# A change to a kernel

A Trainium2 kernel in raw Bass. Each change is traced through the code before it is run; then its result is given, and at the end why.

## The inputs

From the reference program:

~~~python
D_MODEL = 1024
BATCH = 1
SEQ = 256
DEPTH = 1
POOL_WINDOWS = (2, 4, 8, 16)
POOL_GROUPS = 4
POOL_GROUP_DIM = 128
POOL_WIDTH = POOL_GROUPS * POOL_GROUP_DIM
ATTN_HEADS = 8
ATTN_HEAD_DIM = 128
ATTN_WIDTH = ATTN_HEADS * ATTN_HEAD_DIM
KV_DIM = ATTN_HEAD_DIM
IDX_HEADS = 4
IDX_DIM = 64
TOPK_MAX = 256
Q_BLOCK = 128
N_BUCKETS = 32
MAX_DISTANCE = 128
N_MEM = 256
MEM_HEADS = 4
MEM_HEAD_DIM = 128
MEM_WIDTH = MEM_HEADS * MEM_HEAD_DIM
D_FF = -(-8 * D_MODEL // (3 * 256)) * 256
EPS = 1e-6
IN_SPLITS = (POOL_WIDTH, ATTN_WIDTH, KV_DIM, KV_DIM, IDX_HEADS * IDX_DIM, IDX_DIM, IDX_HEADS, D_MODEL, D_MODEL)
IN_WIDTH = sum(IN_SPLITS)
DEPTH_2 = 2
N_A_LAYERS = DEPTH_2 // 2
N_B_LAYERS = DEPTH_2 - N_A_LAYERS
DN_ALPHA = (2.0 * DEPTH_2) ** 0.25
DN_BETA = (8.0 * DEPTH_2) ** -0.25
LN_EPS = 1e-5
FFN_DIM = int(math.ceil(8 * D_MODEL / 3 / 256)) * 256
SGU_HIDDEN = 4 * D_MODEL
SGU_HALF = SGU_HIDDEN // 2
SGU_GROUPS = 8
SGU_GROUP_DIM = SGU_HALF // SGU_GROUPS
def setup_inputs(seed=0):
    out = dict(first_inputs(seed))
    for name, value in second_inputs(seed + 1).items():
        if name != "x":
            out[name + "_2"] = value
    return out
def setup_inputs(seed=0):
    import zlib
    import numpy as np
    out = dict(_drawn_inputs(seed))
    spreads = {}
    factors = {'norm_mix_post': 3.62,
     'pool_scale': 3.472,
     'norm_mem_pre': 4.209,
     'norm_mem_kv': 2.9,
     'norm_mem_post': 4.056,
     'norm_ffn_pre': 3.812,
     'norm_ffn_post': 16.072,
     'rel_table_2': 4.115,
     'sgu_ln_g_2': 8.0,
     'sgu_ln_b_2': 51.23,
     'sgu_b_s_2': 4.786,
     'cmp_b1_2': 24.293}
    for name, (base, spread) in spreads.items():
        noise = np.random.default_rng([zlib.crc32(name.encode()), seed]).standard_normal(out[name].shape)
        drawn = base * np.exp(spread * noise) if base else spread * noise
        out[name] = jnp.asarray(drawn.astype(out[name].dtype))
    for name, factor in factors.items():
        out[name] = (out[name] * factor).astype(out[name].dtype)
    return out
~~~

## The kernel

This version passes the check below. Parts that the changes do not touch are left out, as marked.

~~~python
from contextlib import ExitStack
import numpy as np
import concourse.bass as bass
from concourse import mybir
F32 = mybir.dt.float32
F32R = mybir.dt.float32r
I32 = mybir.dt.int32
ALU = mybir.AluOpType
ACT = mybir.ActivationFunctionType
AX_X = mybir.AxisListType.X
P = 128
D = 1024
S = 256
KD = D // P
DFF = 2816
FC = 256
FSTEPS = DFF // FC
HEADS1, HEADS2 = 8, 16
NCMP = 15
# ... lines 20 to 28 left out
K_ID, K_HOT, K_TRI, K_ICNT, K_BLK, K_CMASK, K_REV, K_END = 0, 128, 640, 896, 960, 964, 996, 1124
# ... lines 30 to 45 left out
    for tb in range(2):
# ... lines 47 to 49 left out
def build(nc, A, out):
    ctx = ExitStack()
    with ctx:
        def sb(name, shape, dt=F32):
            return ctx.enter_context(nc.sbuf_tensor(name, shape, dt))
        def sem(name):
            return ctx.enter_context(nc.semaphore(name))
# ... lines 57 to 61 left out
        st_hi = sb("st_hi", [P, 16, S], F32R)
# ... lines 63 to 65 left out
        silu = sb("silu", [P, 2, FC])
        hidden = sb("hidden", [P, 2, FC])
        res = sb("res", [P, 2, D])
        tmp = sb("tmp", [P, 2, D])
        gb = sb("gb", [P, 2, D])
        con = sb("con", [P, K_END])
        vec = sb("vec", [P, V_END])
        table = sb("table", [P, P])
        sumsq = sb("sumsq", [P, 14])
        stats = sb("stats", [P, 2, 24])
        mv = sb("mv", [P, 2, 2])
# ... lines 77 to 88 stand in the diff
        reverse = con[:, K_REV:K_REV + P]
        def carve(start, *dims):
            n = int(np.prod(dims))
            a = big[:, start:start + n]
            if len(dims) == 2:
                return a.rearrange("p (a b) -> p a b", b=dims[1])
            if len(dims) == 3:
                return a.rearrange("p (a b c) -> p a b c", b=dims[1], c=dims[2])
            if len(dims) == 4:
                return a.rearrange("p (a b c d) -> p a b c d", b=dims[1], c=dims[2], d=dims[3])
            return a
        def view(ap, *dims):
            return bass.AP(ap.tensor, ap.offset, [list(ap.ap[0])] + [list(d) for d in dims])
# ... lines 102 to 131 left out
        bias2 = carve(0, HEADS2, S)
        shifted2 = carve(4096, HEADS2, S)
        q2 = carve(4096, HEADS2 // 2, S)
        k2 = carve(6144, 4, 2, S)
        probT2 = carve(8192, 2, 512)
        v2 = carve(9216, 2, 2, S)
# ... lines 138 to 146 stand in the diff
        cmp_gr = carve(13216, 2, 4, P)
        cmp_w2 = carve(14240, 2, 2, P)
        cmp_x = carve(14752, 2, 256)
        tmpf = tmp[:, :, :].rearrange("p a b -> p (a b)")
        cmp_p = tmpf[:, 0:1024].rearrange("p (x n) -> p x n", n=32)
        cmp_pT = tmpf[:, 1024:2048].rearrange("p (g t) -> p g t", g=4)
# ... lines 153 to 168 left out
        w_used = sem("w_used")
        bank_full = [sem(f"bank_full{b}") for b in range(8)]
        bank_read = [sem(f"bank_read{b}") for b in range(8)]
        hi_rounded = sem("hi_rounded")
# ... lines 173 to 183 left out
        exp_ready = sem("exp_ready")
        prob_ready = sem("prob_ready")
# ... lines 186 to 190 left out
        cmp_f_ready = sem("cmp_f_ready")
        cmp_gr_ready = sem("cmp_gr_ready")
# ... lines 193 to 199 stand in the diff
        pool_step = sem("pool_step")
        out_stored = sem("out_stored")
        unit_loads = []
        unit_len = []
        first = {}
# ... lines 205 to 208 left out
        def unit(w, k0, kt, c0, cols):
# ... lines 210 to 215 left out
        def columns_256(name, w, c0, n):
            first[name] = len(unit_loads)
            for j in range(n):
                unit(w, 0, KD, c0 + 256 * j, 256)
# ... lines 220 to 258 left out
        columns_256("v2", KV, 768, 1)
        columns_256("v2w", KV, 1280, 1)
        for slot in range(2):
            columns_256(("cin", slot), KV, 256 * slot, 1)
            first["cw1", slot] = len(unit_loads)
            for k0 in (0, 8):
                unit(A["cmp_w1_2"][slot], k0, 8, 0, 256)
# ... lines 266 to 274 stand in the diff
        GU = A["w_gate_up"]
        SWIGLU = [(GU[:, 0:DFF], GU[:, DFF:2 * DFF], A["w_down"])]
        for a, b in ((0, 0), (0, 1), (1, 0), (1, 1)):
            SWIGLU.append((A["ffn_w1_2"][a, b], A["ffn_w3_2"][a, b], A["ffn_w2_2"][a, b]))
        def at(base, i=0):
            return base + RING * i, base % RING, base // RING + i
        use = {}
# ... lines 282 to 286 left out
        def plan(key, bank, split=False, times=1, unit=None):
            use[key] = (bank, fills[bank])
            fills[bank] += times
            if unit is None:
                signal[key] = (bank_full[bank], signals[bank] + 1)
                signals[bank] += times
            else:
                signal[key] = (w_used, unit + 1)
            if split:
                plan_split(key, times)
        def plan_split(key, times=1):
# ... lines 298 to 303 left out
        def plan_st(name, tiles=KD):
# ... lines 305 to 389 left out
        plan("kc", 5)
        plan(("cg", 1), 0, unit=first["cw1", 1] + 1)
        plan_ffn(3)
        plan("k2", 4, unit=first["k2"])
# ... lines 394 to 414 stand in the diff
        plan_ffn(4)
        def bank(key):
            return ps[:, use[key][0], :]
        def full(key, i=0):
            s, n = signal[key]
            return s, n + i
        def read(key, i=0):
            b, n = use[key]
            return bank_read[b], n + 1 + i
        def is_full(key):
            return bank_full[use[key][0]], 1
        def is_read(key):
            return bank_read[use[key][0]], 1
# ... lines 428 to 452 left out
        ATT0 = {"self": 0, "mem": HEADS1, "nsa": HEADS1 + 4}
        block = ctx.enter_context(nc.Block())
        @block.sync
        def _(sp):
            for tb in range(2):
                sp.dma_start(res[:, tb, :], A["x"][0, tb * P:tb * P + P, :]).then_inc(x_loaded[tb], 16)
            sp.dma_start(ident, A["shape_consts"][:, K_ID:K_ID + P]).then_inc(ident_loaded, 16)
# ... lines 460 to 508 left out
        def _(pe):
            def room(key):
                b, n = use[key]
                if n:
                    pe.wait_ge(bank_read[b], n)
# ... lines 514 to 522 left out
            def features(u, tiles, k0=0, st=None):
                w = weights(u, KD, unit_len[u] // KD)
                for t, (c, o) in enumerate(tiles):
                    for k in range(KD):
                        if st is not None and t == 0 and k % 4 == 0:
                            wait_st(st, k // 4)
                        mm = product(o, [x[:, k, c:c + P] for x in w], [x[:, k0 + k, :] for x in (st_hi, st_lo)],
                                     k == 0, k == KD - 1)
                return mm
# ... lines 532 to 553 left out
            def wait_st(name, q):
                for tb in range(2):
                    pe.wait_ge(*read(("st", name, tb, q)))
# ... lines 557 to 646 left out
            def feature_pairs(name, n, k0=0, st=None):
                for j in range(n):
                    key = (name, j)
                    room(key)
                    features(first[name] + j, [(0, bank(key)[:, 0:S]), (P, bank(key)[:, S:2 * S])],
                             k0, st if j == 0 else None).then_inc(w_used, 1)
# ... lines 653 to 678 left out
            for t in range(HEADS1 + 3):
                h = t
                if h < HEADS1:
# ... lines 682 to 685 left out
                    L = bank(("L1", h))
# ... lines 687 to 690 left out
                if 0 <= h < HEADS1:
                    room(("T1", h))
                    pe.wait_ge(prob_ready, ATT0["self"] + h + 1)
                    T, pr = bank(("T1", h)), prob1[:, h % 3, :]
# ... lines 695 to 698 left out
                if 0 <= h < HEADS1:
                    room(("O1", h))
                    pe.wait_ge(*read(("T1", h)))
                    O, pT = bank(("O1", h)), probT1[:, h % 2, :]
# ... lines 703 to 879 left out
            def cmp_in(slot):
                key = ("cin", slot)
                room(key)
                features(first["cin", slot], [(0, bank(key)[:, 0:S]), (P, bank(key)[:, S:2 * S])]).then_inc(w_used, 1)
            def cmp_hidden(slot):
# ... lines 885 to 889 left out
                for half in range(2):
# ... lines 891 to 894 left out
                    mm.then_inc(w_used, 1)
            def cmp_turn(slot):
# ... lines 897 to 902 left out
                mm.then_inc(*is_full(key))
# ... lines 904 to 917 left out
            mm.then_inc(*is_full("kc"))
            cmp_hidden(1)
            swiglu(3)
            def keys2(name):
                room(name)
                features(first[name], [(0, bank(name)[:, 0:S]), (P, bank(name)[:, S:2 * S])]).then_inc(w_used, 1)
            keys2("k2")
            cmp_turn(1)
# ... lines 926 to 950 stand in the diff
                for f in range(2):
                    mm = pe.matmul(bank("vc")[:, g * 64:g * 64 + 64], cmp_gr[:, f, g, :],
                                   cmp_w2[:, 1, f, 0:64], start=f == 0, stop=f == 1)
            mm.then_inc(*is_full("vc"))
            pe.wait_ge(*read("g2"))
            room("g2T")
            for tb in range(2):
# ... lines 958 to 1031 stand in the diff
            chunked(first["o2"], 2, KD, lambda c, tb: ("y", "nsa", tb, c), tail=True, waits=heads2,
                    ahead=lambda: turn_st("ln4", res, 0, 0))
            swiglu(4, "ln4", res)
        @block.scalar
        def _(act):
            nxt = [0]
            chain = [0]
            def link(ins):
                chain[0] += 1
                ins.then_inc(act_step, 1)
                act.wait_ge(act_step, chain[0])
            def split(u, s, q, n=UNIT):
                act.wait_ge(raw_loaded[s], 32 * (q + 1))
                if not isinstance(u, int) or u >= RING:
                    act.wait_ge(w_used, u - 2)
                act.copy(whi[:, s, 0:n], raw[:, s, 0:n]).then_inc(whi_ready, 1)
            def upto(u):
                while nxt[0] <= min(u, UNITS - 1):
                    n = nxt[0]
                    split(*at(n), unit_len[n])
                    nxt[0] += 1
            def beside(u):
                upto(u + 2)
            def st_out(name, tb, tiles=KD, k0=0):
                for q in range(tiles // 4):
                    key = ("st", name, tb, q)
                    act.wait_ge(*full(key))
                    act.copy(st_hi[:, k0 + 4 * q:k0 + 4 * q + 4, tb * P:tb * P + P],
                             bank(key).rearrange("p (k t) -> p k t", k=4)).then_inc(hi_rounded, 1)
            def square(name, src, tb, junk):
                c = SQ[name, tb]
                act.activation(junk, src, ACT.Square, accum_out=sumsq[:, c:c + 1]).then_inc(sumsq_ready, 1)
# ... lines 1064 to 1132 left out
            for t in range(HEADS1 + 4):
# ... lines 1134 to 1137 left out
                if t < HEADS1:
                    b = t % 3
                    act.wait_ge(max_ready, ATT0["self"] + t + 1)
                    act.activation(prob1[:, b, 0:P], prob1[:, b, 0:P], ACT.Exp, bias=negmax[:, b, 0:1],
                                   accum_out=rowsum[:, b, 0:1])
                    act.activation(prob1[:, b, P:384], prob1[:, b, P:384], ACT.Exp, bias=negmax[:, b, 1:2],
                                   accum_out=rowsum[:, b, 1:2]).then_inc(exp_ready, 1)
# ... lines 1145 to 1315 left out
            def kv_out(name):
                br = int(name[-1] == "w")
                act.wait_ge(*full(name))
                act.copy(v2[:, :, br, :], bank(name).rearrange("p (a b) -> p a b", a=2)).then_inc(*is_read(name))
            def keys_out(name):
                br = int(name[-1] == "w")
                act.wait_ge(*full(name))
                for x in range(2):
                    for y in range(2):
                        mm = act.copy(k2[64 * x:64 * x + 64, y::2, br, :],
                                      bank(name)[64 * y:64 * y + 64, :].rearrange("p (a b) -> p a b", a=2))
                        if (x, y) != (1, 1):
                            link(mm)
                mm.then_inc(*is_read(name))
# ... lines 1330 to 1342 left out
            def cmp_round(slot):
                act.wait_ge(cmp_f_ready, 2 * slot + 1)
                fh = st_hi[:, 8:12, :].rearrange("p a b -> p (a b)")[:, 0:960]
                act.copy(fh, cmp_f[:, :, :].rearrange("p a b -> p (a b)")).then_inc(hi_rounded, 1)
            def cmp_hidden(slot):
                key = ("cg", slot)
                act.wait_ge(*full(key))
                act.copy(cmp_x[0:60, slot, :], bank(key)[0:60, 0:256]).then_inc(*is_read(key))
# ... lines 1351 to 1372 left out
            for j in range(4, 8):
                bias_out(("rev2", j), bias2[:, 2 * j:2 * j + 2, :])
            act.wait_ge(*full("kc"))
            act.copy(kc[:, :, :].rearrange("p a b -> p (a b)"), bank("kc")[:, 0:P]).then_inc(*is_read("kc"))
            beside(first["cw1", 1])
            beside(first["cw1", 1] + 1)
            cmp_hidden(1)
# ... lines 1380 to 1436 stand in the diff
            swiglu(4, "ln4")
        @block.vector
        def _(dve):
            nxt = [0]
            chain = [0]
            def link(ins):
                chain[0] += 1
                ins.then_inc(dve_step, 1)
                dve.wait_ge(dve_step, chain[0])
            def split(u, s, q, n=UNIT):
# ... lines 1447 to 1449 left out
                dve.tensor_tensor(wlo[:, s, 0:n], raw[:, s, 0:n], whi[:, s, 0:n].bitcast(F32),
                                  ALU.subtract).then_inc(wlo_ready, 1)
            def upto(u):
                while nxt[0] <= min(u, UNITS - 1):
                    n = nxt[0]
                    if n not in BY_POOL:
                        split(*at(n), unit_len[n])
                    nxt[0] += 1
            def beside(u):
                upto(u + 2)
            def st_out(name, tb, tiles=KD, k0=0, part=None):
                for q in range(tiles // 4):
# ... lines 1462 to 1464 left out
                    dve.wait_ge(hi_rounded, split_no[key] + 1)
                    hi, lo = (x[:, k0 + 4 * q:k0 + 4 * q + 4, tb * P:tb * P + P] for x in (st_hi, st_lo))
                    dve.tensor_tensor(lo, bank(key).rearrange("p (k t) -> p k t", k=4), hi.bitcast(F32),
                                      ALU.subtract).then_inc(*is_read(key))
# ... lines 1469 to 1474 left out
            def pre_norm(name, src, dst, tb):
                dve.wait_ge(gb_loaded[1], GB1[name])
                y = root(name, tb)
                for (h, a), (_, o) in zip(halves(src, tb), halves(dst, tb)):
                    dve.scalar_tensor_tensor(o, a, y, gb[:, 1, 512 * h:512 * h + 512], ALU.mult,
                                             ALU.mult).then_inc(xn_ready, 1)
            def post_norm_rms(n, name, tb):
                dve.wait_ge(gb_loaded[0], GB0[n])
                y = root(name, tb)
                for h, t in halves(tmp, tb):
                    key = ("y", n, tb, h)
                    dve.scalar_tensor_tensor(t, bank(key), y, gb[:, 0, 512 * h:512 * h + 512], ALU.mult,
                                             ALU.mult).then_inc(*is_read(key))
# ... lines 1488 to 1612 left out
            for t in range(HEADS1 + 4):
                if t < HEADS1:
                    b = t % 3
                    dve.wait_ge(*full(("L1", t)))
                    L = bank(("L1", t))
# ... lines 1618 to 1709 left out
            def swiglu(n):
# ... lines 1711 to 1716 left out
                def hidden_last(tb):
                    key = ("hid_last", n, tb)
                    dve.wait_ge(hi_rounded, split_no[key] + 1)
                    hi, lo = (x[:, 8:10, tb * P:tb * P + P] for x in (st_hi, st_lo))
# ... lines 1721 to 1782 left out
            def um_low(n):
                j = SGU_ORDER[n]
                dve.wait_ge(um_rounded, n + 1)
                hi, lo = (x[:, 2 * j:2 * j + 2, :] for x in (st_hi, st_lo))
# ... lines 1787 to 1823 left out
            def cmp_in(slot):
# ... lines 1825 to 1827 left out
                dve.tensor_tensor(view(cmp_f[:, 0, 0:1], (60, 16), (15, 4), (1, 15)),
                                  view(e[:, 0, 0:1], (1, 16), (P, 4), (8, 15)),
                                  view(pe_vec, (1, 16), (0, 4), (0, 15)), ALU.add).then_inc(cmp_f_ready, 1)
                fh, fl = (x[:, 8:12, :].rearrange("p a b -> p (a b)")[:, 0:960] for x in (st_hi, st_lo))
                dve.wait_ge(hi_rounded, split_no["cf", slot] + 1)
                dve.tensor_tensor(fl, cmp_f[:, :, :].rearrange("p a b -> p (a b)"), fh.bitcast(F32),
                                  ALU.subtract).then_inc(cmp_f_ready, 1)
# ... lines 1835 to 1846 left out
            beside(first["k2"])
            st_out("ln3", 0, k0=8)
            st_out("ln3", 1, k0=8)
            beside(first["k2w"])
            for j in range(4, 8):
                dve.wait_ge(*read(("rev2", j)))
# ... lines 1853 to 1920 stand in the diff
            for tb in range(2):
                sum_out("nsa", tb, 0, False)
            upto(first["ffn", 4])
            post_norm_ln("nsa", "ln4", False, early=True)
# ... lines 1925 to 1927 left out
        def _(pool):
            chain = [0]
            def link(ins):
                chain[0] += 1
                ins.then_inc(pool_step, 1)
                pool.wait_ge(pool_step, chain[0])
# ... lines 1934 to 1945 left out
            def split(u):
# ... lines 1947 to 1950 left out
                pool.tensor_tensor(wlo[:, s, 0:n], raw[:, s, 0:n], whi[:, s, 0:n].bitcast(F32),
                                   ALU.subtract).then_inc(wlo_ready, 1)
# ... lines 1953 to 1963 left out
            pool.dma_start(table[0:32, HEADS1:HEADS1 + HEADS2], A["rel_table_2"]).then_inc(table_loaded, 16)
# ... lines 1965 to 2044 left out
            pool.dma_start(shifted2[:, :, :], bass.AP(bias_rows, HEADS1 * 512,
                                                      [[1, P], [512, HEADS2], [1, S]])).then_inc(bias2_loaded, 16)
# ... lines 2047 to 2052 left out
            pool.memset(cmp_g[:, :, :, :], 0.0).then_inc(zeros_ready, 1)
            layer_norm(("ffn", 2), first["v2"])
            load_norm(3)
# ... lines 2056 to 2081 stand in the diff
            load_norm(5)
            for tb in range(2):
                var_root(("ffn", 4), tb)
_MATRICES = ["x", "mem", "norm_mix_pre", "norm_mem_kv", "norm_mem_pre", "norm_ffn_pre", "norm_mix_post", "w_in", "pool_w", "w_proj_pool", "w_proj_attn", "rel_bias_table",
             "w_out", "norm_mem_post", "w_q_mem", "w_kv_mem", "w_o_mem", "norm_ffn_post", "w_gate_up", "w_down",
             "rel_table_2", "ln_g_2", "ln_b_2", "ffn_w1_2", "ffn_w3_2", "ffn_w2_2", "sgu_w_in_2", "sgu_ln_g_2",
             "sgu_ln_b_2", "sgu_w_s_2", "sgu_w_out_2", "kv_w_2", "cmp_w1_2", "cmp_w2_2", "nsa_w_qg_2", "nsa_w_o_2"]
def _columns(v):
    return np.ascontiguousarray(np.asarray(v).reshape(-1, P).T)
def kernel(**inputs):
# ... lines 2092 to 2095 left out
    parts = [_columns(inputs["pool_scale"])]
# ... lines 2097 to 2101 left out
    A = {name: nc.dram_tensor(f"in_{name}", a.shape, mybir.dt.from_np(a.dtype), kind="ExternalInput").ap()
         for name, a in arrays.items()}
# ... lines 2104 to 2107 left out
~~~

## The check

Each version is built for the chip and then run in the instruction-level simulator with its race detector on. The run must end, and the outputs must be finite and agree with the reference within bounds. A version can fail by a data race, a semaphore race, a deadlock, NaN or inf, wrong values, a read of memory that it has not written, or a refusal by the build. The simulator fills memory that was never written with NaN and refuses most reads of bytes that still belong to an earlier tile. The race detector takes semaphore waits and drains, with what follows from them, as order. Queue order serves between TensorE's matmuls and transposes, except in the row-tile case below; on another engine it does not order a compute instruction's write after an earlier compute instruction's read, whatever the distance. It also counts as data races, when nothing orders them, two engines on one PSUM bank and 32-partition quadrant, reads included; two matmuls from different row tiles of one tiling mode into one bank and quadrant; and two Pool instructions in which different Q7 cores both read or both write the same 16 partitions, the cores being counted from each operand's start partition. A wait on an engine's compute instruction covers its earlier compute instructions. Most reads of SBUF or PSUM bytes last written under another tensor's name are refused, padding included.

## Change 1, to the kernel above

~~~diff
--- before.py
+++ after.py
@@ -77,12 +77,12 @@
         meansq = sb("meansq", [P, 48])
         rstd = sb("rstd", [P, 48])
         top8 = sb("top8", [P, 8])
-        rowmax = sb("rowmax", [P, 4, 4])
+        rowmax = sb("rowmax", [P, 6, 4])
         negmax = sb("negmax", [P, 3, 4])
-        rowsum = sb("rowsum", [P, 4, 4])
-        factor = sb("factor", [P, 4, 4])
+        rowsum = sb("rowsum", [P, 6, 4])
+        factor = sb("factor", [P, 6, 4])
         cmp_stat = sb("cmp_stat", [P, 3, 32])
-        big = sb("big", [P, 16000])
+        big = sb("big", [P, 16384])
         ps = ctx.enter_context(nc.psum_tensor("ps", [P, 8, 512], F32))
         bias_rows = nc.dram_tensor("bias_rows", [P, 512], F32)
         ident = con[:, K_ID:K_ID + P]
@@ -138,9 +138,9 @@
         kc = carve(10240, 4, 32)
         vc = carve(10368, 4, 4, 64)
         gate2 = carve(11392, 2, 48)
-        prob2 = carve(11488, 4, 768)
-        probT2b = carve(14560, 2, 256)
-        gateT2 = carve(15072, S)
+        prob2 = carve(11488, 6, 768)
+        probT2b = hidden
+        gateT2 = silu[:, 0, :]
         cmp_e = carve(11488, 4, P)
         cmp_f = carve(12000, 16, 60)
         cmp_g = carve(12960, 2, 4, 32)
@@ -193,7 +193,9 @@
         cmp_exp_in = sem("cmp_exp_in")
         cmp_exp_out = sem("cmp_exp_out")
         cmp_sum_ready = sem("cmp_sum_ready")
-        sums_inverted = sem("sums_inverted")
+        factor_ready = sem("factor_ready")
+        even_scored = sem("even_scored")
+        prob_end_ready = sem("prob_end_ready")
         cmp_p_ready = sem("cmp_p_ready")
         act_step = sem("act_step")
         dve_step = sem("dve_step")
@@ -266,9 +268,9 @@
         swiglu_units(3)
         columns_256("k2", KV, 512, 1)
         columns_256("k2w", KV, 1024, 1)
-        columns_256("q2", A["nsa_w_qg_2"][0], 0, 4)
         first["g2"] = len(unit_loads)
         unit(A["nsa_w_qg_2"][0], 0, KD, D, 48)
+        columns_256("q2", A["nsa_w_qg_2"][0], 0, 4)
         chunks_512("o2", A["nsa_w_o_2"][0], 0, 2, KD)
         swiglu_units(4)
         UNITS = len(unit_loads)
@@ -394,21 +396,25 @@
         plan(("cgT", 1), 6)
         plan("k2w", 5, unit=first["k2w"])
         plan_st("ln3")
+        plan("g2", 0, unit=first["g2"])
+        plan("vc", 7)
+        plan("g2T", 6)
         for j in range(4):
-            plan(("q2", j), j, unit=first["q2"] + j)
-        plan(("Lc", 0), 5)
-        plan(("Lc", 1), 7)
-        plan("g2", 4, unit=first["g2"])
-        plan("vc", 6)
-        plan("g2T", 4)
+            plan(("q2", j), 3, unit=first["q2"] + j)
+        plan(("Lc", 0, 0), 4)
+        plan(("Lc", 0, 1), 5)
         plan(("Tc", 0), 6)
-        plan(("Tc", 1), 7)
-        for h in range(HEADS2):
-            plan(("L2", h, 0), 2 * (h % 2))
-            plan(("L2", h, 1), 2 * (h % 2) + 1)
-            plan(("T2", h), 6 + h % 2)
+        plan(("Lc", 1, 0), 3)
+        plan(("Tc", 1), 3)
         for i in range(HEADS2 // 2):
+            plan(("L2a", i), 0)
+            plan(("L2", 2 * i), 1)
+            plan(("L2", 2 * i + 1), 2)
+            plan(("T2", 2 * i), 6)
+            plan(("T2", 2 * i + 1), 7)
             plan(("T2b", i), 5)
+            if i == 0:
+                plan(("Lc", 1, 1), 5)
             plan(("O2", i), 4, split=True)
         plan_y("nsa", first["o2"], 2)
         plan_st("ln4")
@@ -926,25 +932,107 @@
             keys2("k2w")
             for tb in range(2):
                 transpose_st("ln3", res, tb)
-            feature_pairs("q2", 4, 8, st="ln3")
-            for j in range(4):
-                pe.wait_ge(*read(("q2", j)))
-            for y in range(2):
-                room(("Lc", y))
-            for h in range(HEADS2):
-                g, j, r = h // 4, h % 4, 64 * (h % 2)
-                for tb in range(2):
-                    c = ((g * 2 + tb) * 2 + j // 2) * 16
-                    mm = pe.matmul(bank(("Lc", h % 2))[:, c:c + 16], q2[r:r + 64, h // 2, tb * P:tb * P + P],
-                                   kc[r:r + 64, g, 0:16], start=True, stop=True)
-                if h >= HEADS2 - 2:
-                    mm.then_inc(*is_full(("Lc", h % 2)))
             room("g2")
             w = weights(first["g2"], KD, 48)
             for k in range(KD):
+                if k % 4 == 0:
+                    wait_st("ln3", k // 4)
                 mm = product(bank("g2")[0:48, 0:S], [x[:, k, :] for x in w], [x[:, 8 + k, :] for x in (st_hi, st_lo)],
                              k == 0, k == KD - 1)
             mm.then_inc(w_used, 1)
+            def queries(j, parts=(0, 1)):
+                key = ("q2", j)
+                if 0 in parts:
+                    room(key)
+                mm = features(first["q2"] + j, [(P * x, bank(key)[:, S * x:S * x + S]) for x in parts], 8)
+                if 1 in parts:
+                    mm.then_inc(w_used, 1)
+            def scores2(i):
+                for h in ((2 * i,) if i % 2 == 0 else ()):
+                    pe.wait_ge(*read(("q2", h // 4)))
+                room(("L2a", i))
+                for tb, y in ((0, 0), (1, 1), (1, 0), (0, 1)):
+                    h, n, r = 2 * i + y, P * (tb + 1), 64 * y
+                    if tb:
+                        room(("L2", h))
+                        o = bank(("L2", h))
+                    else:
+                        o = bank(("L2a", i))[:, S * y:S * y + S]
+                        if y:
+                            pe.wait_ge(even_scored, i + 1)
+                    mm = pe.matmul(o.rearrange("p (a b) -> p a b", a=2), q2[r:r + 64, i, tb * P:tb * P + P],
+                                   k2[r:r + 64, i // 2, :, 0:n], start=True, stop=True)
+                    if tb:
+                        mm.then_inc(*is_full(("L2", h)))
+                    elif y == 0:
+                        mm.then_inc(even_scored, 1)
+                mm.then_inc(*is_full(("L2a", i)))
+            def cmp_scores(a):
+                for j in (2 * a, 2 * a + 1):
+                    pe.wait_ge(*read(("q2", j)))
+                for y in range(2):
+                    room(("Lc", a, y))
+                for h in range(8 * a, 8 * a + 8):
+                    g, j, r = h // 4, h % 4, 64 * (h % 2)
+                    key = ("Lc", a, h % 2)
+                    for tb in range(2):
+                        c = (((g % 2) * 2 + tb) * 2 + j // 2) * 16
+                        mm = pe.matmul(bank(key)[:, c:c + 16], q2[r:r + 64, h // 2, tb * P:tb * P + P],
+                                       kc[r:r + 64, g, 0:16], start=True, stop=True)
+                    if h % 8 >= 6:
+                        mm.then_inc(*is_full(key))
+            def cmp_turn_p(a):
+                pe.wait_ge(cmp_p_ready, a + 1)
+                room(("Tc", a))
+                for g in (2 * a, 2 * a + 1):
+                    for tb in range(2):
+                        c = ((g % 2) * 2 + tb) * P
+                        x = (g * 2 + tb) * 4
+                        mm = pe.transpose(bank(("Tc", a))[:, c:c + P],
+                                          cmp_p[:, x:x + 4, :].rearrange("p a b -> p (a b)"), ident)
+                mm.then_inc(*is_full(("Tc", a)))
+            def turn2(i):
+                for h in (2 * i, 2 * i + 1):
+                    pe.wait_ge(prob_ready, ATT0["nsa"] + h + 1)
+                    pe.wait_ge(prob_end_ready, h + 1)
+                    pr = prob2[:, h % 6, :]
+                    room(("T2", h))
+                    T = bank(("T2", h))
+                    for br in range(2):
+                        pe.transpose(T[:, 2 * br * P:2 * br * P + P], pr[:, br * P:br * P + P], ident)
+                        mm = pe.transpose(T[:, (2 * br + 1) * P:(2 * br + 2) * P], pr[:, S + br * S:S + br * S + P],
+                                          ident)
+                    mm.then_inc(*is_full(("T2", h)))
+                key = ("T2b", i)
+                room(key)
+                for h in (2 * i, 2 * i + 1):
+                    pr = prob2[:, h % 6, :]
+                    T = bank(key)[:, S * (h % 2):S * (h % 2) + S]
+                    for br in range(2):
+                        mm = pe.transpose(T[:, br * P:br * P + P], pr[:, S + br * S + P:S + br * S + S], ident)
+                mm.then_inc(*is_full(key))
+            def values2(i):
+                key, g = ("O2", i), i // 2
+                room(key)
+                if i % 4 == 0:
+                    pe.wait_ge(*read("vc"))
+                    pe.wait_ge(*read(("Tc", i // 4)))
+                O = [bank(key)[64 * y:64 * y + 64, :] for y in range(2)]
+                for y in range(2):
+                    pe.matmul(O[y][:, 0:S], vc[:, g, (2 * i + y) % 4, :], cmp_pT[:, g, :], start=True, stop=False)
+                for h in (2 * i, 2 * i + 1):
+                    pe.wait_ge(*read(("T2", h)))
+                for br in range(2):
+                    for y in range(2):
+                        pe.matmul(O[y][:, 0:S], v2[:, 0, br, g * 64:g * 64 + 64],
+                                  probT2[:, y, br * S:br * S + S], start=False, stop=False)
+                pe.wait_ge(*read(("T2b", i)))
+                for br in range(2):
+                    for y in range(2):
+                        mm = pe.matmul(O[y][:, P:S], v2[:, 1, br, g * 64:g * 64 + 64], probT2b[:, y, br * P:br * P + P],
+                                       start=False, stop=br == 1)
+                mm.then_inc(*is_full(key))
+            queries(0)
             pe.wait_ge(cmp_gr_ready, 1)
             room("vc")
             for g in range(4):
@@ -958,74 +1046,28 @@
                 mm = pe.transpose(bank("g2T")[:, 48 * tb:48 * tb + 48], gateT2[0:48, tb * P:tb * P + P],
                                   ident[0:48, 0:48])
             mm.then_inc(*is_full("g2T"))
-            def scores2(i):
-                for tb in range(2):
-                    n = P * (tb + 1)
-                    for h in (2 * i, 2 * i + 1):
-                        key, r = ("L2", h, tb), 64 * (h % 2)
-                        room(key)
-                        pe.matmul(bank(key)[:, 0:2 * n].rearrange("p (a b) -> p a b", a=2),
-                                  q2[r:r + 64, i, tb * P:tb * P + P], k2[r:r + 64, i // 2, :, 0:n], start=True,
-                                  stop=True).then_inc(*is_full(key))
-            def turn2(h):
-                pe.wait_ge(prob_ready, ATT0["nsa"] + h + 1)
-                pr = prob2[:, h % 4, :]
-                room(("T2", h))
-                T = bank(("T2", h))
-                for br in range(2):
-                    pe.transpose(T[:, 2 * br * P:2 * br * P + P], pr[:, br * P:br * P + P], ident)
-                    mm = pe.transpose(T[:, (2 * br + 1) * P:(2 * br + 2) * P], pr[:, S + br * S:S + br * S + P], ident)
-                mm.then_inc(*is_full(("T2", h)))
-                key = ("T2b", h // 2)
-                if h % 2 == 0:
-                    room(key)
-                T = bank(key)[:, S * (h % 2):S * (h % 2) + S]
-                for br in range(2):
-                    mm = pe.transpose(T[:, br * P:br * P + P], pr[:, S + br * S + P:S + br * S + S], ident)
-                if h % 2:
-                    mm.then_inc(*is_full(key))
-            def values2(i):
-                key, g = ("O2", i), i // 2
-                room(key)
-                for h in (2 * i, 2 * i + 1):
-                    pe.wait_ge(*read(("T2", h)))
-                pe.wait_ge(*read(("T2b", i)))
-                O = [bank(key)[64 * y:64 * y + 64, :] for y in range(2)]
-                for y in range(2):
-                    pe.matmul(O[y][:, 0:S], vc[:, g, (2 * i + y) % 4, :], cmp_pT[:, g, :], start=True, stop=False)
-                for br in range(2):
-                    for y in range(2):
-                        pe.matmul(O[y][:, P:S], v2[:, 1, br, g * 64:g * 64 + 64], probT2b[:, y, br * P:br * P + P],
-                                  start=False, stop=False)
-                for br in range(2):
-                    for y in range(2):
-                        mm = pe.matmul(O[y][:, 0:S], v2[:, 0, br, g * 64:g * 64 + 64],
-                                       probT2[:, y, br * S:br * S + S], start=False, stop=br == 1)
-                mm.then_inc(*is_full(key))
             pe.wait_ge(*read("k2"))
             pe.wait_ge(*read("k2w"))
             scores2(0)
+            queries(1)
+            cmp_scores(0)
             scores2(1)
-            pe.wait_ge(cmp_p_ready, 1)
-            for q in range(2):
-                room(("Tc", q))
-                for g in (2 * q, 2 * q + 1):
-                    for tb in range(2):
-                        c = ((g % 2) * 2 + tb) * P
-                        x = (g * 2 + tb) * 4
-                        mm = pe.transpose(bank(("Tc", q))[:, c:c + P],
-                                          cmp_p[:, x:x + 4, :].rearrange("p a b -> p (a b)"), ident)
-                mm.then_inc(*is_full(("Tc", q)))
-            for i in range(HEADS2 // 2):
-                turn2(2 * i)
-                turn2(2 * i + 1)
-                if i + 2 < HEADS2 // 2:
-                    scores2(i + 2)
-                if i == 0:
-                    pe.wait_ge(*read("vc"))
-                    pe.wait_ge(*read(("Tc", 0)))
-                    pe.wait_ge(*read(("Tc", 1)))
+            queries(2)
+            scores2(2)
+            cmp_turn_p(0)
+            turn2(0)
+            queries(3, (0,))
+            scores2(3)
+            queries(3, (1,))
+            values2(0)
+            cmp_scores(1)
+            for i in range(1, HEADS2 // 2):
+                turn2(i)
+                if i + 3 < HEADS2 // 2:
+                    scores2(i + 3)
                 values2(i)
+                if i == 3:
+                    cmp_turn_p(1)
             def heads2(q):
                 for j in range(4 * q + 2, 4 * q + 4):
                     pe.wait_ge(*read(("O2", j)))
@@ -1380,57 +1422,80 @@
             swiglu(3)
             warm_up(ACT.Gelu)
             beside(first["k2"])
+            keys_out("k2")
             cmp_gelu(1)
             beside(first["k2w"])
             st_out("ln3", 0, k0=8)
             st_out("ln3", 1, k0=8)
+            keys_out("k2w")
             warm_up(ACT.Sigmoid)
-            for j in range(4):
-                beside(first["q2"] + j)
+            def queries_out(j):
                 act.wait_ge(*full(("q2", j)))
                 act.mul(q2[:, 2 * j:2 * j + 2, :].rearrange("p a b -> p (a b)"), bank(("q2", j)),
                         0.125).then_inc(*is_read(("q2", j)))
-                if j < 2:
-                    keys_out(("k2", "k2w")[j])
+            def exp2(i):
+                def part(h, x):
+                    b = h % 6
+                    lo = (0, P, S, 2 * S)[x]
+                    n = (P, P, S, S)[x]
+                    return act.activation(prob2[:, b, lo:lo + n], prob2[:, b, lo:lo + n], ACT.Exp,
+                                          bias=rowmax[:, b, x:x + 1], scale=-1.0, accum_out=rowsum[:, b, x:x + 1])
+                for h in (2 * i + 1, 2 * i):
+                    act.wait_ge(*read(("L2", h)))
+                    for x in (2, 3):
+                        part(h, x)
+                act.wait_ge(*read(("L2a", i)))
+                for h in (2 * i, 2 * i + 1):
+                    part(h, 0)
+                    part(h, 1).then_inc(exp_ready, 1)
+            def cmp_exp(a):
+                x = cmp_p[:, 16 * a:16 * a + 16, 0:16]
+                act.wait_ge(cmp_exp_in, a + 1)
+                act.activation(x, x, ACT.Exp).then_inc(cmp_exp_out, 1)
+            def cmp_turned(a):
+                act.wait_ge(*full(("Tc", a)))
+                act.copy(cmp_pT[:, 2 * a:2 * a + 2, :].rearrange("p a b -> p (a b)"),
+                         bank(("Tc", a))).then_inc(*is_read(("Tc", a)))
+            def turned2(i):
+                for h in (2 * i, 2 * i + 1):
+                    act.wait_ge(*full(("T2", h)))
+                    act.copy(probT2[:, h % 2, :], bank(("T2", h))).then_inc(*is_read(("T2", h)))
+            def heads_out(i):
+                act.wait_ge(*full(("O2", i)))
+                act.copy(st_hi[:, i, :], bank(("O2", i))[:, 0:S]).then_inc(hi_rounded, 1)
             beside(first["g2"])
             act.wait_ge(*full("g2"))
             act.copy(gateT2[0:48, :], bank("g2")[0:48, 0:S]).then_inc(*is_read("g2"))
+            beside(first["q2"])
+            queries_out(0)
             act.wait_ge(*full("g2T"))
             act.activation(gate2[:, :, :].rearrange("p a b -> p (a b)"), bank("g2T")[:, 0:96],
                            ACT.Sigmoid).then_inc(*is_read("g2T"))
             warm_up(ACT.Exp)
-            act.wait_ge(cmp_exp_in, 1)
-            act.activation(cmp_p[:, :, 0:16], cmp_p[:, :, 0:16], ACT.Exp).then_inc(cmp_exp_out, 1)
-            def exp2(h):
-                b = h % 4
-                for tb in range(2):
-                    act.wait_ge(*read(("L2", h, tb)))
-                for x in range(4):
-                    lo = (0, P, S, 2 * S)[x]
-                    n = (P, P, S, S)[x]
-                    mm = act.activation(prob2[:, b, lo:lo + n], prob2[:, b, lo:lo + n], ACT.Exp,
-                                        bias=rowmax[:, b, x:x + 1], scale=-1.0, accum_out=rowsum[:, b, x:x + 1])
-                mm.then_inc(exp_ready, 1)
-            def heads_out(i):
-                act.wait_ge(*full(("O2", i)))
-                act.copy(st_hi[:, i, :], bank(("O2", i))[:, 0:S]).then_inc(hi_rounded, 1)
+            beside(first["q2"] + 1)
             exp2(0)
+            queries_out(1)
+            cmp_exp(0)
             exp2(1)
-            for q in range(2):
-                act.wait_ge(*full(("Tc", q)))
-                act.copy(cmp_pT[:, 2 * q:2 * q + 2, :].rearrange("p a b -> p (a b)"),
-                         bank(("Tc", q))).then_inc(*is_read(("Tc", q)))
+            upto(first["o2"])
+            queries_out(2)
+            cmp_turned(0)
             exp2(2)
+            turned2(0)
+            queries_out(3)
             exp2(3)
-            for i in range(HEADS2 // 2):
-                if i:
-                    heads_out(i - 1)
-                for h in (2 * i, 2 * i + 1):
-                    act.wait_ge(*full(("T2", h)))
-                    act.copy(probT2[:, h % 2, :], bank(("T2", h))).then_inc(*is_read(("T2", h)))
-                for h in (2 * i + 4, 2 * i + 5):
-                    if h < HEADS2:
-                        exp2(h)
+            cmp_exp(1)
+            for i in range(1, HEADS2 // 2):
+                heads_out(i - 1)
+                if i == 4:
+                    cmp_turned(1)
+                turned2(i)
+                if i + 3 < HEADS2 // 2:
+                    exp2(i + 3)
+                if i + 3 == HEADS2 // 2:
+                    upto(first["o2"] + 1)
+                if i + 2 == HEADS2 // 2:
+                    upto(first["o2"] + 2)
             heads_out(HEADS2 // 2 - 1)
             for k in range(4):
                 beside(first["o2"] + k)
@@ -1853,68 +1918,100 @@
             flat = cmp_p[:, :, :]
             link(dve.memset(flat[:, :, 0:16], BIG_NEG))
             link(dve.memset(flat[:, :, 16:32], 0.0))
-            for j in range(4):
-                beside(first["q2"] + j)
             beside(first["g2"])
-            for y in range(2):
-                dve.wait_ge(*full(("Lc", y)))
-                for tb in range(2):
-                    n, c0 = ((7, P + 31), (NCMP, 31))[tb]
-                    mm = dve.tensor_tensor(view(flat[:, 4 * tb + y, 0:1], (256, 4), (64, 2), (1, n)),
-                                           view(bank(("Lc", y))[:, 32 * tb:32 * tb + 1], (64, 4), (16, 2), (1, n)),
-                                           view(bias2[:, y, c0:c0 + 1], (4 * S, 4), (2 * S, 2), (16, n)), ALU.add)
-                    if tb == 0:
-                        link(mm)
-                mm.then_inc(*is_read(("Lc", y)))
-                dve.wait_ge(*read(("Lc", y)))
-            link(dve.tensor_reduce(cmp_stat[:, 0, :], flat[:, :, 0:16], AX_X, ALU.max))
-            dve.tensor_tensor(flat[:, :, 0:16], flat[:, :, 0:16], view(cmp_stat[:, 0, 0:1], (1, 32), (0, 16)),
-                              ALU.subtract).then_inc(cmp_exp_in, 1)
+            beside(first["q2"])
             dve.wait_ge(*full("vc"))
             for j in range(4):
                 mm = dve.tensor_scalar(vc[:, :, j, :], bank("vc")[:, 0:256].rearrange("p (g d) -> p g d", g=4),
                                        con[:, K_BLK + j:K_BLK + j + 1], None, ALU.mult)
             mm.then_inc(*is_read("vc"))
             def max2(i):
-                if i >= 2:
-                    dve.wait_ge(*full(("T2b", i - 2)))
-                for tb in range(2):
-                    n = P * (tb + 1)
-                    for h in (2 * i, 2 * i + 1):
-                        b = h % 4
-                        dve.wait_ge(*full(("L2", h, tb)))
-                        L = bank(("L2", h, tb))
-                        for br in range(2):
-                            lo = S * tb + n * br
-                            mm = dve.tensor_tensor_reduce(prob2[:, b, lo:lo + n], L[:, n * br:n * br + n],
-                                                          bias2[:, h, S - n:S], -1.0, 3e38, ALU.add, ALU.min,
-                                                          rowmax[:, b, 2 * tb + br:2 * tb + br + 1])
-                        mm.then_inc(*is_read(("L2", h, tb)))
+                if i >= 3:
+                    dve.wait_ge(*full(("T2b", i - 3)))
+                def part(h, tb, L):
+                    b, n = h % 6, P * (tb + 1)
+                    for br in range(2):
+                        lo = S * tb + n * br
+                        mm = dve.tensor_tensor_reduce(prob2[:, b, lo:lo + n], L[:, n * br:n * br + n],
+                                                      bias2[:, h, S - n:S], -1.0, 3e38, ALU.add, ALU.min,
+                                                      rowmax[:, b, 2 * tb + br:2 * tb + br + 1])
+                    return mm
+                for h in (2 * i + 1, 2 * i):
+                    dve.wait_ge(*full(("L2", h)))
+                    part(h, 1, bank(("L2", h))).then_inc(*is_read(("L2", h)))
+                dve.wait_ge(*full(("L2a", i)))
+                part(2 * i, 0, bank(("L2a", i))[:, 0:S])
+                part(2 * i + 1, 0, bank(("L2a", i))[:, S:2 * S]).then_inc(*is_read(("L2a", i)))
             def heads_out(i):
                 key = ("O2", i)
                 dve.wait_ge(hi_rounded, split_no[key] + 1)
                 dve.tensor_tensor(st_lo[:, i, :], bank(key)[:, 0:S], st_hi[:, i, :].bitcast(F32),
                                   ALU.subtract).then_inc(*is_read(key))
-            dve.wait_ge(cmp_exp_out, 1)
-            link(dve.tensor_reduce(cmp_stat[:, 1, :], flat[:, :, 0:16], AX_X, ALU.add))
-            dve.reciprocal(cmp_stat[:, 2, :], cmp_stat[:, 1, :]).then_inc(cmp_sum_ready, 1)
-            def invert(i):
+            def cmp_in_exp(a):
+                part = flat[:, 16 * a:16 * a + 16, 0:16]
+                for y in range(2):
+                    key = ("Lc", a, y)
+                    dve.wait_ge(*full(key))
+                    for tb in range(2):
+                        n, c0 = ((7, P + 31), (NCMP, 31))[tb]
+                        mm = dve.tensor_tensor(view(flat[:, 16 * a + 4 * tb + y, 0:1], (256, 2), (64, 2), (1, n)),
+                                               view(bank(key)[:, 32 * tb:32 * tb + 1], (64, 2), (16, 2), (1, n)),
+                                               view(bias2[:, 8 * a + y, c0:c0 + 1], (4 * S, 2), (2 * S, 2), (16, n)),
+                                               ALU.add)
+                        if tb == 0:
+                            link(mm)
+                    mm.then_inc(*is_read(key))
+                    dve.wait_ge(*read(key))
+                link(dve.tensor_reduce(cmp_stat[:, 0, 16 * a:16 * a + 16], part, AX_X, ALU.max))
+                dve.tensor_tensor(part, part, view(cmp_stat[:, 0, 16 * a:16 * a + 1], (1, 16), (0, 16)),
+                                  ALU.subtract).then_inc(cmp_exp_in, 1)
+            def cmp_sum(a):
+                dve.wait_ge(cmp_exp_out, a + 1)
+                x = slice(16 * a, 16 * a + 16)
+                link(dve.tensor_reduce(cmp_stat[:, 1, x], flat[:, x, 0:16], AX_X, ALU.add))
+                dve.reciprocal(cmp_stat[:, 2, x], cmp_stat[:, 1, x]).then_inc(cmp_sum_ready, 1)
+            def factors2(i):
                 for h in (2 * i, 2 * i + 1):
+                    b = h % 6
                     dve.wait_ge(exp_ready, HEADS1 + h + 1)
-                    dve.reciprocal(factor[:, h % 4, :], rowsum[:, h % 4, :]).then_inc(sums_inverted, 1)
-            max2(0)
-            max2(1)
-            invert(0)
-            for i in range(HEADS2 // 2):
-                if i + 1 < HEADS2 // 2:
-                    invert(i + 1)
-                if i:
-                    heads_out(i - 1)
+                    if h == 0:
+                        dve.wait_ge(*read("g2T"))
+                    link(dve.reciprocal(factor[:, b, :], rowsum[:, b, :]))
+                    fac = factor[:, b, :].rearrange("p (a c) -> p a c", a=2)
+                    dve.tensor_tensor(fac, fac, gate2[:, :, 3 * h + 1:3 * h + 3], ALU.mult).then_inc(factor_ready, 1)
+                    dve.wait_ge(factor_ready, h + 1)
+                    seg = prob2[:, b, 2 * S:3 * S]
+                    dve.tensor_scalar(seg, seg, factor[:, b, 3:4], None, ALU.mult).then_inc(prob_end_ready, 1)
+            def turned2(i):
                 dve.wait_ge(*full(("T2b", i)))
                 dve.tensor_copy(probT2b[:, :, :].rearrange("p a b -> p (a b)"),
                                 bank(("T2b", i))).then_inc(*is_read(("T2b", i)))
+            max2(0)
+            beside(first["q2"] + 1)
+            factors2(0)
+            cmp_in_exp(0)
+            max2(1)
+            cmp_sum(0)
+            factors2(1)
+            max2(2)
+            upto(first["o2"])
+            turned2(0)
+            factors2(2)
+            max2(3)
+            cmp_in_exp(1)
+            for i in range(1, HEADS2 // 2):
+                turned2(i)
+                if i + 3 < HEADS2 // 2:
+                    max2(i + 3)
+                if i == 1:
+                    cmp_sum(1)
+                heads_out(i - 1)
                 if i + 2 < HEADS2 // 2:
-                    max2(i + 2)
+                    factors2(i + 2)
+                if i + 3 == HEADS2 // 2:
+                    upto(first["o2"] + 1)
+                if i + 2 == HEADS2 // 2:
+                    upto(first["o2"] + 2)
             heads_out(HEADS2 // 2 - 1)
             beside(first["o2"])
             beside(first["o2"] + 1)
@@ -2056,26 +2153,29 @@
             layer_norm(("ffn", 3), first["k2"])
             load_norm(4)
             flat = cmp_p[:, :, :]
-            pool.wait_ge(cmp_sum_ready, 1)
-            pool.wait_ge(*read("g2T"))
-            fac = view(cmp_stat[:, 2, 0:1], (8, 4), (4, 2), (1, 4))
-            link(pool.tensor_tensor(fac, fac, view(gate2[:, 0, 0:1], (12, 4), (48, 2), (3, 4)), ALU.mult))
-            link(pool.tensor_tensor(flat[:, :, 0:16], flat[:, :, 0:16], view(cmp_stat[:, 2, 0:1], (1, 32), (0, 16)),
-                                    ALU.mult))
-            for tb in range(2):
-                part = view(flat[:, 4 * tb, 0:1], (256, 4), (32, 4), (1, 16))
-                mm = pool.tensor_tensor(part, part, view(con[:, K_CMASK + 16 * tb:K_CMASK + 16 * tb + 1], (0, 4), (0, 4),
-                                                         (1, 16)), ALU.mult)
-                if tb == 0:
-                    link(mm)
-            mm.then_inc(cmp_p_ready, 1)
+            def cmp_weights(a):
+                pool.wait_ge(cmp_sum_ready, a + 1)
+                if a == 0:
+                    pool.wait_ge(*read("g2T"))
+                part = flat[:, 16 * a:16 * a + 16, 0:16]
+                fac = view(cmp_stat[:, 2, 16 * a:16 * a + 1], (8, 2), (4, 2), (1, 4))
+                link(pool.tensor_tensor(fac, fac, view(gate2[:, 0, 24 * a:24 * a + 1], (12, 2), (48, 2), (3, 4)),
+                                        ALU.mult))
+                link(pool.tensor_tensor(part, part, view(cmp_stat[:, 2, 16 * a:16 * a + 1], (1, 16), (0, 16)), ALU.mult))
+                for tb in range(2):
+                    part = view(flat[:, 16 * a + 4 * tb, 0:1], (256, 2), (32, 4), (1, 16))
+                    mm = pool.tensor_tensor(part, part, view(con[:, K_CMASK + 16 * tb:K_CMASK + 16 * tb + 1], (0, 2),
+                                                             (0, 4), (1, 16)), ALU.mult)
+                    if tb == 0:
+                        link(mm)
+                mm.then_inc(cmp_p_ready, 1)
             for h in range(HEADS2):
-                b = h % 4
-                pool.wait_ge(sums_inverted, h + 1)
-                fac = factor[:, b, :].rearrange("p (a c) -> p a c", a=2)
-                link(pool.tensor_tensor(fac, fac, gate2[:, :, 3 * h + 1:3 * h + 3], ALU.mult))
-                for x in range(4):
-                    seg = prob2[:, b, (0, P, S, 2 * S)[x]:(P, S, 2 * S, 3 * S)[x]]
+                b = h % 6
+                if h in (2, 8):
+                    cmp_weights(h // 8)
+                pool.wait_ge(factor_ready, h + 1)
+                for x in range(3):
+                    seg = prob2[:, b, (0, P, S)[x]:(P, S, 2 * S)[x]]
                     mm = pool.tensor_scalar(seg, seg, factor[:, b, x:x + 1], None, ALU.mult)
                 mm.then_inc(prob_ready, 1)
             layer_norm("nsa", first["ffn", 4])
~~~

### Trace

1. Hunks in order.
- Six slots for `rowmax`, `rowsum`, `factor`; `big` grows 16000 to 16384 words.
- `prob2` has six slots; `probT2b` becomes `hidden`, `gateT2` becomes `silu[:, 0, :]`.
- Semaphores `factor_ready`, `even_scored`, `prob_end_ready` replace `sums_inverted`.
- Unit `g2` precedes the `q2` units.
- Bank plan: `q2` on 3, `Lc` in four pieces, `L2a` on 0, `L2` on 1/2, `Tc` on 6/3.
- TensorE: `queries`, `scores2`, `cmp_scores`, `cmp_turn_p`, `turn2`, `values2` are reordered.
- ScalarE: `keys_out` moves earlier, with new `exp2`, `cmp_exp` and `turned2` orders. VectorE: `cmp_in_exp`, `cmp_sum`, `factors2`, and the last probability segment. Pool: `cmp_weights(a)` and segments 0..2.

2. Space. `prob2` ends at 11488 + 6*768 = 16096, inside 16384. SBUF growth is 384*4 + 3*8*4 = 1632 bytes per partition. Several allocations are left out, so no total can be formed. `hidden` is [P, 2, 256], the old `probT2b` shape, and `silu[:, 0, :]` is 256 wide.

3. Do new `prob2` slots hit live data? Slots 2..4 cover 13024..15328: `cmp_gr`, `cmp_w2`, `cmp_x`. TensorE issues the `vc` matmuls before `scores2(0)`, and `max2(0)` waits for `full(("L2", 1))`, so their reads are finished. The `cgT` work that used `cmp_x` lies earlier still. Slots 0 and 1 replace `cmp_e`, `cmp_f`, `cmp_g`, whose consumers precede `cmp_gr_ready` or the vc signal.

4. Reused names. ScalarE writes `gateT2` after `full("g2")`; g2 waits on `wait_st("ln3", ...)`, which follows all of ffn 3, the last user of `silu`. TensorE reads only rows 0:48, those written. `probT2b` is written in full after `full(("T2b", i))`, also after ffn 3. Before `swiglu(4)` both engines pass `heads_out(7)`, and the O2 signal covers the last `probT2b` read. The name stays `hidden` throughout.

5. `keys_out("k2")` now runs earlier and writes words 6144..8191, formerly `shifted2`. ScalarE has already run `bias_out(("rev2", j), ...)` to j = 7, so the matmuls reading `shifted2` are complete. `queries_out(0)` comes later still.

6. Bank order against plan.
- Bank 3: q2 0, 1, 2, 3, `Lc(1,0)`, `Tc(1)`. TensorE uses the same order.
- Bank 5: `Lc(0,1)`, T2b 0, `Lc(1,1)`, T2b 1. TensorE runs `cmp_scores(0)`, `turn2(0)`, `values2(0)`, `cmp_scores(1)`, `turn2(1)`: it matches.
- Bank 4: `Lc(0,0)`, then O2. Bank 6: g2T, `Tc(0)`, even T2. Bank 7: vc, odd T2. Bank 0: g2, L2a.
Increments of one `bank_read` by different engines are separated by `room`.

7. Row tiles. L2a holds y = 0 (rows 0..63) and y = 1 (rows 64..127) in one bank. The order is (0,0), (1,1), (1,0), (0,1); the last does `pe.wait_ge(even_scored, i + 1)` and the first increments it once per i. Banks 1 and 2 hold one row tile each, and so do the `Lc` pieces. The second `start` clears bits, but the first product is complete and nothing accumulates onto it.

8. `values2`. Both `start=True` matmuls cover 0:S on separate quadrants, then everything adds. The last matmuls, which carry the `stop`, write P:S only. On the chip `last_mm` behaves as 0x0, as the PSUM page of the Trainium skill says, so the sums are complete. How the builder treats it is not shown.

9. Start of the pipeline, with G = `first["g2"]`. ScalarE `beside(G)` splits to G+2 and needs w_used >= G, given by k2w. `beside(q2)` reaches G+3 after g2. `beside(q2 + 1)` reaches G+4 and needs q2_0. `upto(o2)` is G+5, needing w_used >= G+3, given by `queries(1)`. VectorE follows the same units. `queries(2)` and `queries(3)` use G+3 and G+4, both split beforehand.

10. Can the first trips deadlock? TensorE: scores 0, queries 1, `cmp_scores(0)`; that last needs `queries_out(1)`, after `exp2(0)`, after `max2(0)`. VectorE needs only `exp2(0)` before `cmp_in_exp(0)`. `cmp_sum(0)` gets `cmp_exp(0)`; Pool finishes h = 0, 1 and then `cmp_weights(0)`, releasing `cmp_turn_p(0)`. `cmp_turned(0)` frees bank 6 for T2 0. `max2(3)` waits for T2b 0 and scores 3, both issued before `values2(0)`. `queries_out(3)` precedes `cmp_scores(1)`, and `cmp_in_exp(1)` frees bank 5 for T2b 1. No cycle.

11. Middle and end. At i = 1, `turned2(1)` needs prob_ready 3 and 4 of nsa, from `factors2(1)`; `max2(4)` needs scores 4, issued after `turn2(1)`; `heads_out(0)` frees bank 4 for O2 1. `factors2(3)` needs `exp2(3)`, done before ScalarE's loop. At i = 4, `cmp_turned(1)` serves `values2(4)`, whose `cmp_turn_p(1)` was issued at i = 3. At i = 5 and 6, `upto(o2+1)` and `upto(o2+2)` need q2_2 and q2_3 used. The i = 7 trip adds no new producer.

12. Slot reuse. `max2(4)` writes slots 2 and 3 after `full(("T2b", 1))`; TensorE had waited on `prob_ready` and `prob_end_ready` for h = 2, 3. `rowmax` readers are covered by `exp_ready`, taken in `factors2(1)`. `rowsum` is rewritten by `exp2(4)` after `read(("L2", 9))`, later than the linked reciprocals. `factor` for pair i+2 overwrites pair i-1 after T2b i is full, hence after both Pool and VectorE reads. `probT2` for pair i is written after `heads_out(i - 1)` saw O2 full.

13. VectorE and Pool share a head: VectorE scales 2S:3S with column 3, Pool scales 0:2S with columns 0..2. They are disjoint, and both follow `factor_ready`. VectorE waits on `factor_ready, h + 1` before reading its own product, and the reciprocal is linked.

14. Indices. `exp2` x = 2, 3 covers S:2S and 2S:3S, as tb = 1 of `max2` writes; x = 0, 1 matches tb = 0. `exp_ready` rises once per head in order. `Lc` column (((g%2)*2+tb)*2+j//2)*16 gives steps 64, 32, 16, and the views use them. Gate offset 24a is 3*8a. `scores2(i)` waits on q2 at even i: i = 2, 4, 6 take j = 1, 2, 3.

15. State regions: queries read tiles 8..15, while `heads_out` writes 0..7. `hi_rounded` order stays ln3, then O2. Splitting `queries(3)` around `scores2(3)` leaves w_used incremented once.

16. Nothing printed breaks. The riskiest new access is the odd head's matmul into bank 0, closed by the `even_scored` wait. Remaining risks are the unseen SBUF total, the unseen `BY_POOL` set, and the partial `stop`. The forecast is a pass.

Verdict before the run: it passes the check (chance of passing: 83 in 100).

### Result

The version passed the check.

## Why change 1 passed

A near version failed with a data race:

~~~text
PsumBankConflict: PSUM bank conflict (core 0): PE WRITE(ps) and the earlier PE WRITE(ps) both use PSUM bank 0, partitions 0-31, and nothing orders them: the earlier instruction is PE instruction #6110 and engine PE is only synchronized with PE instructions through #6099. PSUM collision: two Tensor Engine matmuls from different row tiles (stationary operands at SBUF partitions 0 and 64, tiling mode 64x128) write the same PSUM bank quadrant (partitions 0-127 and 0-127) without ordering. The PE array runs different row tiles of one tiling mode concurrently; on trn2 this is NRT error 1004 (PSUM_COLLISION) at 4 or more fp32 columns per matmul and silently wrong sums at 1-2 columns.
[cut]
~~~

From that version to this one:

~~~diff
--- before.py
+++ after.py
@@ -195,4 +195,5 @@
         cmp_sum_ready = sem("cmp_sum_ready")
         factor_ready = sem("factor_ready")
+        even_scored = sem("even_scored")
         prob_end_ready = sem("prob_end_ready")
         cmp_p_ready = sem("cmp_p_ready")
@@ -958,8 +959,12 @@
                     else:
                         o = bank(("L2a", i))[:, S * y:S * y + S]
+                        if y:
+                            pe.wait_ge(even_scored, i + 1)
                     mm = pe.matmul(o.rearrange("p (a b) -> p a b", a=2), q2[r:r + 64, i, tb * P:tb * P + P],
                                    k2[r:r + 64, i // 2, :, 0:n], start=True, stop=True)
                     if tb:
                         mm.then_inc(*is_full(("L2", h)))
+                    elif y == 0:
+                        mm.then_inc(even_scored, 1)
                 mm.then_inc(*is_full(("L2a", i)))
             def cmp_scores(a):
@@ -1480,4 +1485,5 @@
             queries_out(3)
             exp2(3)
+            cmp_exp(1)
             for i in range(1, HEADS2 // 2):
                 heads_out(i - 1)
@@ -1487,6 +1493,4 @@
                 if i + 3 < HEADS2 // 2:
                     exp2(i + 3)
-                if i == 1:
-                    cmp_exp(1)
                 if i + 3 == HEADS2 // 2:
                     upto(first["o2"] + 1)
@@ -1995,4 +1999,5 @@
             factors2(2)
             max2(3)
+            cmp_in_exp(1)
             for i in range(1, HEADS2 // 2):
                 turned2(i)
@@ -2000,6 +2005,4 @@
                     max2(i + 3)
                 if i == 1:
-                    cmp_in_exp(1)
-                if i == 2:
                     cmp_sum(1)
                 heads_out(i - 1)
~~~

`scores2` puts both heads' tb = 0 scores in bank 0: `o = bank(("L2a", i))[:, S * y:S * y + S]`. The even head's stationary operand starts at partition 0, the odd head's at 64, so they are different row tiles. The columns are disjoint, but each product covers partitions 0-127 of the same bank.

The code orders the pair. The even product does `mm.then_inc(even_scored, 1)`, and the odd one first does `pe.wait_ge(even_scored, i + 1)`. With one increment per `i`, the target matches. The tb = 1 products use banks 1 and 2, one row tile each. The next trip's `room(("L2a", i))` waits until bank 0 has been read.

The near version lacks the semaphore, wait and increment. It also calls `cmp_exp(1)`, `cmp_in_exp(1)` and `cmp_sum(1)` later, but these are ScalarE and VectorE steps that do not touch bank 0. Its message reports two PE writes to bank 0, with stationary operands at partitions 0 and 64 and PE synchronized only through #6099 when the earlier write is #6110. It names no lines; the even and odd tb = 0 products fit its bank and operand starts, and the version that orders them passed. The two tb = 1 products already stood between them there, and that distance gave no order.

The deciding rule comes from the message. The Trainium skill's PSUM page agrees: row tiles may not access one bank at once, and software must synchronize them. The passing simulation does not establish behaviour on a chip (not run).

The trace in hindsight. The forecast was right. Step 7 decided it: it ran the order (0,0), (1,1), (1,0), (0,1) and closed the bank 0 pair with `even_scored`.

Step 3 is false in "Slots 0 and 1 replace `cmp_e`, `cmp_f`, `cmp_g`": slot 2 starts at 13024 and `cmp_g` covers 12960..13215, so 64 of its 256 words lie in slot 1 and 192 in slot 2.

Step 10 is false in "VectorE needs only `exp2(0)` before `cmp_in_exp(0)`": `beside(first["q2"] + 1)` and `read("g2T")` stand before it too, and it waits itself on `full(("Lc", a, y))`.

Steps 2, 8 and 16 left the unseen space total, `BY_POOL` and the partial `stop` open; the pass settles these for the build and simulator only.

To carry over. When a change packs products of two 64-row stationary operands, starting at partitions 0 and 64, into one PSUM bank and quadrant in one tiling mode, check for a semaphore wait that covers the earlier write, or an explicit drain, between the two TensorE writes; disjoint columns and other matmuls in between do not order them.
